# A change to a kernel

A Trainium2 kernel in Tile. Each change is traced through the code before it is run; then its result is given, and at the end why.

## The inputs

From the reference program:

~~~python
D_MODEL = 1024
BATCH = 1
SEQ = 2048
DEPTH = 1
MIX_WIDTH = D_MODEL
ATTN_HEAD_DIM = 64
ATTN_WIDTH = MIX_WIDTH // 2
ATTN_HEADS = ATTN_WIDTH // ATTN_HEAD_DIM
ATTN_KV_HEADS = ATTN_HEADS // 4
ATTN_KV_WIDTH = ATTN_KV_HEADS * ATTN_HEAD_DIM
WINDOW = 128
ATTN_BLOCK = 128
HGRN_KEY_DIM = 128
HGRN_WIDTH = MIX_WIDTH - ATTN_WIDTH
HGRN_HEADS = HGRN_WIDTH // HGRN_KEY_DIM
HGRN_VAL_DIM = HGRN_WIDTH // HGRN_HEADS
HGRN_KEY_WIDTH = HGRN_HEADS * HGRN_KEY_DIM
CHUNK = 64
IN_SPLITS = (ATTN_WIDTH, ATTN_KV_WIDTH, ATTN_KV_WIDTH, HGRN_KEY_WIDTH, HGRN_KEY_WIDTH, HGRN_WIDTH, HGRN_WIDTH)
IN_COLS = sum(IN_SPLITS)
IN_OFFSETS = tuple(int(s) for s in np.cumsum(IN_SPLITS)[:-1])
D_FF = ((8 * D_MODEL) // 3 + 255) // 256 * 256
CONV_WIDTH = 3
N_MOD = 6
EPS = 1e-6
kernel_name = "hymba_style_swa_sink_hgrn2_convffn_adaln"
_drawn_inputs = setup_inputs
def setup_inputs(seed: int = 0) -> dict:
    key = jax.random.key(seed)
    ks = jax.random.split(key, 18)
    f32 = jnp.float32
    def normal(k, shape, scale):
        return jax.random.normal(k, shape, f32) * scale
    def gain(k, shape):
        return 1.0 + 0.05 * jax.random.normal(k, shape, f32)
    return {
        "x": normal(ks[0], (BATCH, SEQ, D_MODEL), 1.0),
        "c": normal(ks[1], (BATCH, D_MODEL), 1.0),
        "ada_w": normal(ks[2], (DEPTH, D_MODEL, N_MOD * D_MODEL), 0.5 * D_MODEL ** -0.5),
        "ada_b": normal(ks[3], (DEPTH, N_MOD * D_MODEL), 0.02),
        "mix_norm_g": gain(ks[4], (DEPTH, D_MODEL)),
        "w_in": normal(ks[5], (DEPTH, D_MODEL, IN_COLS), D_MODEL ** -0.5),
        "b_in": normal(ks[6], (DEPTH, IN_COLS), 0.02),
        "attn_sinks": normal(ks[7], (DEPTH, ATTN_HEADS), 0.5),
        "attn_out_g": gain(ks[8], (DEPTH, ATTN_WIDTH)),
        "hgrn_lb_logits": normal(ks[9], (DEPTH + 1, HGRN_KEY_WIDTH), 0.5),
        "hgrn_out_g": gain(ks[10], (DEPTH, HGRN_WIDTH)),
        "w_out": normal(ks[11], (DEPTH, MIX_WIDTH, D_MODEL), MIX_WIDTH ** -0.5),
        "ffn_norm_g": gain(ks[12], (DEPTH, D_MODEL)),
        "w_up": normal(ks[13], (DEPTH, D_MODEL, 2 * D_FF), D_MODEL ** -0.5),
        "conv_w": normal(ks[14], (DEPTH, CONV_WIDTH, D_FF), CONV_WIDTH ** -0.5),
        "conv_b": normal(ks[15], (DEPTH, D_FF), 0.02),
        "w_down": normal(ks[16], (DEPTH, D_FF, D_MODEL), D_FF ** -0.5),
        "final_norm_g": gain(ks[17], (D_MODEL,)),
    }
def setup_inputs(seed=0):
    import zlib
    import numpy as np
    out = dict(_drawn_inputs(seed))
    spreads = {}
    factors = {'mix_norm_g': 4.266,
     'b_in': 4.078,
     'attn_sinks': 200.0,
     'attn_out_g': 25.741,
     'hgrn_lb_logits': 8.0,
     'hgrn_out_g': 7.74,
     'ffn_norm_g': 4.108,
     'conv_b': 26.143}
    for name, (base, spread) in spreads.items():
        noise = np.random.default_rng([zlib.crc32(name.encode()), seed]).standard_normal(out[name].shape)
        drawn = base * np.exp(spread * noise) if base else spread * noise
        out[name] = __import__('jax').numpy.asarray(drawn.astype(out[name].dtype))
    for name, factor in factors.items():
        out[name] = (out[name] * factor).astype(out[name].dtype)
    return out
~~~

## The kernel

This version passes the check below. Parts that the changes do not touch are left out, as marked.

~~~python
from contextlib import ExitStack
import concourse.bass as bass
import concourse.tile as tile
from concourse import mybir
from concourse.masks import make_identity
from concourse._compat import with_exitstack
F32 = mybir.dt.float32
F32R = mybir.dt.float32r
I32 = mybir.dt.int32
U32 = mybir.dt.uint32
AF = mybir.ActivationFunctionType
ALU = mybir.AluOpType
# ... lines 13 to 15 left out
P = 128
D = 1024
KT = D // P
T = 2048
NB = T // P
EPS = 1e-6
GT = 512
NG = T // GT
BPG = GT // P
HT = 1024
# ... lines 26 to 29 left out
def kernel_body(ctx, tc, x, c, ada_w, ada_b, mix_norm_g, w_in, b_in, attn_sinks, attn_out_g,
# ... lines 31 to 33 left out
    V, S, G, TE, SY = nc.vector, nc.scalar, nc.gpsimd, nc.tensor, nc.sync
# ... lines 35 to 37 left out
    wout_v = w_out[0].rearrange("(k p) n -> p k n", p=P)
    wup_v = w_up[0].rearrange("(k p) n -> p k n", p=P)
    wdn_v = w_down[0]
    const = ctx.enter_context(tc.tile_pool(name="const", bufs=1))
    dram = ctx.enter_context(tc.tile_pool(name="dram", bufs=1, space=DRAM))
    psp = ctx.enter_context(tc.tile_pool(name="psp", bufs=1, space=PSUM))
    mix_d = [dram.tile([P, BPG, KT, P], F32, name=f"mix_d{i}") for i in range(NG)]
    x1_d = [dram.tile([P, D], F32, name=f"x1_d{i}") for i in range(NB)]
    h2_d = [dram.tile([P, KT, HT], F32, name=f"h2_d{i}") for i in range(T // HT)]
    act_d = [[dram.tile([P, HT], F32, name=f"act_d{i}_{ff}") for ff in range(NFF)] for i in range(T // HT)]
    mod_d = dram.tile([16, P], F32, name="mod_d")
    BANKS = {"mm": 3, "hg": 2, "at": 2, "tp": 1}
    def bank(name, tag):
        return psp.tile([P, 512], F32, tag=tag, bufs=BANKS[tag], name=name)
    turn = [0]
    def spare(name, tags=("hg", "hg", "at", "at")):
        turn[0] += 1
        return bank(name, tags[turn[0] % len(tags)])
    wp = ctx.enter_context(tc.tile_pool(name="wp", bufs=3))
# ... lines 57 to 63 stand in the diff
    V.memset(ones, 1.0)
    mhalf = const.tile([P, 8], F32, name="mhalf")
    V.memset(mhalf, -0.5)
    cols = const.tile([P, 208], F32, name="cols")
    names = {}
    def load_rows(eng, dst, specs, base):
        r = 0
        for nm, src, n, view in specs:
            d = dst[r:r + n, :]
            if view is not None:
# ... lines 74 to 80 left out
    def col(nm, i=0, n=1):
# ... lines 82 to 85 left out
    def mod_piece(raw, t, ps, eng):
        if eng is TE:
            n, rhs = KT, cond
        else:
            eng.tensor_tensor(out=raw, in0=raw, in1=cond.unsqueeze(2).broadcast_to([P, KT, P]), op=ALU.mult)
            for n in (4, 2):
                eng.tensor_tensor(out=raw[:, 0:n, :], in0=raw[:, 0:n, :], in1=raw[:, n:2 * n, :], op=ALU.add)
            rhs = ones
        for k in range(n):
            TE.matmul(ps[:, 0:1], lhsT=raw[:, k, :], rhs=rhs[:, k:k + 1], start=k == 0, stop=k == n - 1)
        V.tensor_tensor(out=modc[:, t:t + 1], in0=ps[:, 0:1], in1=col("ada_b", t), op=ALU.add)
    def mod_ab(slot, gname, shift0, scale0, k0, n):
        ks_ = slice(k0, k0 + n)
        V.scalar_tensor_tensor(out=abm[:, slot, ks_], in0=modc[:, scale0 + k0:scale0 + k0 + n], scalar=1.0,
                               in1=col(gname, k0, n), op0=ALU.add, op1=ALU.mult)
        V.tensor_copy(out=abm[:, slot + 1, ks_], in_=modc[:, shift0 + k0:shift0 + k0 + n])
    def rstd_of(pool, ss, n, width, nm):
        v = pool.tile([P, n], F32, tag="rs_v", bufs=4, name=f"rv_{nm}")
        G.tensor_scalar(out=v, in0=ss, scalar1=1.0 / width, scalar2=EPS, op0=ALU.mult, op1=ALU.add)
        r = pool.tile([P, n], F32, tag="rs_r", bufs=4, name=f"rr_{nm}")
        G.tensor_tensor(out=r, in0=v, in1=mhalf[:, 0:n], op=ALU.pow)
        return r
    def split(src, hi, lo, hi_eng=None, lo_eng=None):
        if hi_eng is V:
            V.tensor_copy(out=hi, in_=src)
        else:
            S.activation(hi, src, AF.Copy)
        (lo_eng or V).tensor_tensor(out=lo, in0=src, in1=hi.bitcast(F32), op=ALU.subtract)
    def norm_rows(pool, xt, nm, tag, bufs):
        ss = pool.tile([P, 2], F32, tag="ss", bufs=4, name=f"ss_{nm}")
        for i in range(2):
            junk = pool.tile([P, 512], F32, tag=tag, bufs=bufs, name=f"junk_{nm}_{i}")
            S.activation(junk, xt[:, i * 512:(i + 1) * 512], AF.Square, accum_out=ss[:, i:i + 1])
        V.tensor_tensor(out=ss[:, 0:1], in0=ss[:, 0:1], in1=ss[:, 1:2], op=ALU.add)
        return rstd_of(pool, ss[:, 0:1], 1, D, nm)
    def modulate_k(pool, xn, slot, k, hhi, hlo, nm, tag, bufs, ps, hi_eng=None):
        for b in range(BPG):
            TE.transpose(ps[:, b * P:(b + 1) * P], xn[b][:, k * P:(k + 1) * P], ident)
        hf = pool.tile([P, GT], F32, tag=tag, bufs=bufs, name=f"hf_{nm}_{k}")
        S.activation(hf, ps, AF.Identity, scale=abm[:, slot, k:k + 1], bias=abm[:, slot + 1, k:k + 1])
        split(hf, hhi[:, k, :], hlo[:, k, :], hi_eng)
    def mm3(ps, lh, ll, rh, rl, first, last):
# ... lines 128 to 136 stand in the diff
        rA = su.tile([P, P], F32, name="rA")
        rc = su.tile([KT, P], F32, name="rc")
        SY.dma_start(out=rc, in_=rows_of(c[0]))
        nA = load_rows(S, rA, [
            ("ada_b", rows_of(ada_b[0]), 48, None),
            ("mix_g", rows_of(mix_norm_g[0]), 8, None),
            ("b_in", rows_of(b_in[0]), 22, None),
        ], 0)
        psC = bank("rowsC", "tp")
        TE.transpose(psC[:, 0:KT], rc, ident[0:KT, 0:KT])
        cond = const.tile([P, KT], F32, name="cond")
        S.activation(cond, psC[:, 0:KT], AF.Sigmoid)
        V.tensor_tensor(out=cond, in0=psC[:, 0:KT], in1=cond, op=ALU.mult)
# ... lines 150 to 156 stand in the diff
            ada0[t] = su.tile([P, KT, P], F32, tag="ada0", bufs=8, name=f"ada0_{t}")
            SY.dma_start(out=ada0[t], in_=ada_v[:, :, t * P:(t + 1) * P])
        xs += [load_x(b) for b in range(BPG)]
        load_ada0(KT)
        load_ada0(0)
        psA = bank("rowsA", "tp")
# ... lines 163 to 169 stand in the diff
                V.tensor_scalar(out=t, in0=t, scalar1=r, scalar2=None, op0=ALU.mult)
        def new_h(nm):
            return (hp_.tile([P, KT, GT], F32R, tag="hhi", name=f"hhi_{nm}"),
                    hp_.tile([P, KT, GT], F32R, tag="hlo", name=f"hlo_{nm}"))
        def load_w(c0, nm):
            r = w_raw([P, KT, P], nm)
            SY.dma_start(out=r, in_=win_v[:, :, c0:c0 + P])
            w = w_tiles([P, KT, P], nm)
            split(r, w[0], w[1])
            return w
        def load_wi(pp, nm):
            c0 = 1792 + pp * 256
            ws = []
            for q in range(2):
                r = w_raw([P, 4, 256], f"{nm}_{q}")
                SY.dma_start(out=r, in_=win_v[:, 4 * q:4 * q + 4, c0:c0 + 256])
                w = w_tiles([P, 4, 256], f"{nm}_{q}")
                split(r, w[0], w[1])
                ws.append(w)
            return ws
        def load_wq(pp, nm):
            ws = [w_tiles([P, KT, P], f"{nm}_{jj}") for jj in range(2)]
            for q in range(2):
                kq = slice(4 * q, 4 * q + 4)
                r = w_raw([P, 4, 2, P], f"{nm}_{q}")
                for kvg in range(2):
                    c0 = kvg * 256 + pp * P
                    SY.dma_start(out=r[:, :, kvg, :], in_=win_v[:, kq, c0:c0 + P])
                for jj in range(2):
                    wh, wl = (t[:, kq, :].rearrange("p k (g e) -> p k g e", g=2) for t in ws[jj])
                    split(r[:, :, :, jj * 64:(jj + 1) * 64], wh, wl)
            return ws
        units = []
        for g in range(NG):
            def add(key, fn, a):
                units.append(((g,) + key, fn, a, f"w{g}_" + "_".join(str(e) for e in key)))
# ... lines 206 to 218 left out
            for h in range(4):
                add(("hg", h), load_w, 2304 + h * P)
        index = {u[0]: n for n, u in enumerate(units)}
        loaded = []
        def weights(*key, ahead=2):
            n = index[key]
            while len(loaded) < min(n + 1 + ahead, len(units)):
                _, fn, a, nm = units[len(loaded)]
                loaded.append(fn(a, nm))
# ... lines 228 to 231 left out
        for i, c0 in enumerate(first_cols):
            r = w_raw([P, KT, P], f"w0_{i}")
            SY.dma_start(out=r, in_=win_v[:, :, c0:c0 + P])
            if i < 2:
                w = w_tiles([P, KT, P], f"w0_{i}")
            else:
                w = (su.tile([P, KT, P], F32R, name=f"w0h_{i}"), su.tile([P, KT, P], F32R, name=f"w0l_{i}"))
            split(r, w[0], w[1], lo_eng=G if i % 2 else V)
            w0.append(w)
        for b in range(BPG):
            norm_x(xs[b], b)
        hh = new_h("0")
        ps0 = [bank(f"ps0_{i}", "mm" if i < 3 else "hg") for i in range(4)]
        def first_mod(k):
            if k > 0:
                load_ada0(KT + k)
                load_ada0(k)
            mod_piece(ada0[KT + k], KT + k, bank(f"mod_ps{KT + k}", "at"), V)
# ... lines 250 to 256 stand in the diff
        for k in range(KT):
            if k + 1 < KT:
                first_h(k + 1)
            if k + 2 < KT:
                first_mod(k + 2)
            for i in range(4):
                mm3(ps0[i], w0[i][0][:, k, :], w0[i][1][:, k, :], hh[0][:, k, :], hh[1][:, k, :], k == 0, k == KT - 1)
        weights(0, "i", 0, ahead=0)
        rB = su.tile([P, P], F32, name="rB")
        nB = load_rows(SY, rB, [
# ... lines 267 to 274 left out
        psB = bank("rowsB", "tp")
        TE.transpose(psB[:, 0:nB], rB[0:nB, :], ident[0:nB, 0:nB])
        V.tensor_copy(out=cols[:, nA:nA + nB], in_=psB[:, 0:nB])
        lbt = su.tile([P, 4, 4], F32, name="lbt")
        V.tensor_tensor(out=lbt[:, 0, :], in0=col("lb", 0, 4), in1=col("lb", 4, 4), op=ALU.max)
        V.tensor_tensor(out=lbt[:, 1, :], in0=col("lb", 0, 4), in1=lbt[:, 0, :], op=ALU.subtract)
        V.tensor_tensor(out=lbt[:, 2, :], in0=col("lb", 4, 4), in1=lbt[:, 0, :], op=ALU.subtract)
        S.activation(lbt[:, 1:3, :], lbt[:, 1:3, :], AF.Exp)
        V.tensor_tensor(out=lbt[:, 2, :], in0=lbt[:, 1, :], in1=lbt[:, 2, :], op=ALU.add)
        V.reciprocal(out=lbt[:, 2, :], in_=lbt[:, 2, :])
        lbc = m1.tile([P, 4], F32, name="lbc")
        V.tensor_tensor(out=lbc, in0=lbt[:, 1, :], in1=lbt[:, 2, :], op=ALU.mult)
        omc = m1.tile([P, 4], F32, name="omc")
        V.tensor_scalar(out=omc, in0=lbc, scalar1=-1.0, scalar2=1.0, op0=ALU.mult, op1=ALU.add)
        sink = m1.tile([P, 8], F32, name="sink")
        SY.dma_start(out=sink, in_=attn_sinks[0].partition_broadcast(P))
        nsink = m1.tile([P, 8], F32, name="nsink")
        V.tensor_scalar(out=nsink, in0=sink, scalar1=-1.0, scalar2=None, op0=ALU.mult)
        bi_bc = m1.tile([P, 512], F32, name="bi_bc")
        SY.dma_start(out=bi_bc, in_=b_in[0, 1792:2304].partition_broadcast(P))
        ip = su.tile([P, P], I32, name="ip")
        G.iota(ip, pattern=[[0, P]], base=0, channel_multiplier=1)
        it = su.tile([P, P], I32, name="it")
        G.iota(it, pattern=[[1, P]], base=0, channel_multiplier=0)
        ix = su.tile([P, P], I32, name="ix")
        V.tensor_tensor(out=ix, in0=ip, in1=it, op=ALU.bitwise_xor)
        fx = su.tile([P, P], F32, name="fx")
        V.tensor_copy(out=fx, in_=ix)
        fp = su.tile([P, P], F32, name="fp")
        V.tensor_copy(out=fp, in_=ip)
        ft = su.tile([P, P], F32, name="ft")
        V.tensor_copy(out=ft, in_=it)
        mc_q = m1.tile([P, P], U32, name="mc_q")
        V.tensor_tensor(out=mc_q, in0=ft, in1=fp, op=ALU.is_le)
        mc_s = m1.tile([P, P], F32, name="mc_s")
        V.tensor_tensor(out=mc_s, in0=fp, in1=ft, op=ALU.is_le)
        mp_s = m1.tile([P, P], F32, name="mp_s")
        V.tensor_tensor(out=mp_s, in0=fp, in1=ft, op=ALU.is_gt)
        up_s = su.tile([P, P], F32, name="up_s")
# ... lines 314 to 320 stand in the diff
        def bc4(m):
# ... lines 322 to 327 stand in the diff
        def mod_end():
            for k in range(KT):
                mod_ab(2, "ffn_g", 24, 32, k, 1)
            gp = bank("gates_t", "tp")
            TE.transpose(gp[0:8, 0:P], modc[:, 16:24], ident)
            TE.transpose(gp[0:8, P:2 * P], modc[:, 40:48], ident)
            grow = m1.tile([8, 2, P], F32, name="grow")
            V.tensor_copy(out=grow, in_=gp[0:8, 0:2 * P].rearrange("p (a b) -> p a b", a=2))
            for i in range(2):
                SY.dma_start(out=mod_d[8 * i:8 * i + 8, :], in_=grow[:, i, :])
        for g in range(NG):
            hhi, hlo = hh
# ... lines 340 to 346 stand in the diff
                        mod_end()
            def proj(w, name):
                ps = bank(name, "mm")
                for k in range(KT):
                    mm3(ps, w[0][:, k, :], w[1][:, k, :], hhi[:, k, :], hlo[:, k, :], k == 0, k == KT - 1)
                return ps
            def proj_i():
                i_tok = mt.tile([P, BPG, 512], F32, tag="i_tok", bufs=1, name=f"itok_{g}")
                for pp in range(2):
                    ws = weights(g, "i", pp)
                    for bp in range(2):
                        ps = bank(f"ps_i{g}_{pp}_{bp}", "mm").rearrange("p (a b) -> p a b", a=2)
# ... lines 359 to 365 left out
                        V.tensor_tensor(out=i_tok[:, 2 * bp:2 * bp + 2, cs], in0=ps,
                                        in1=bi_bc[:, cs].unsqueeze(1).broadcast_to([P, 2, 256]), op=ALU.add)
                return i_tok
            def proj_attn():
                ps = proj(weights(g, "k", 0), f"ps_k{g}")
# ... lines 371 to 377 stand in the diff
                    TE.transpose(ps[:, b * P:(b + 1) * P], vT[:, b * P:(b + 1) * P], ident)
                v_tok = mt2.tile([P, BPG, P], F32, tag="v_tok", name=f"vtok_{g}")
                V.tensor_copy(out=v_tok, in_=ps.rearrange("p (a b) -> p a b", a=BPG))
                qT = []
                for pp in range(2):
                    ws = weights(g, "qp", pp)
                    for jj in range(2):
                        j = 2 * pp + jj
                        ps = proj(ws[jj], f"ps_q{g}_{j}")
                        t = mt2.tile([P, GT], F32, tag=f"qT{j}", bufs=1, name=f"qT_{g}_{j}")
                        S.activation(t, ps, AF.Identity, bias=col("qb", j))
                        qT.append(t)
                return qT, kT, v_tok
            def attention(qT, kT, v_tok):
                st_, cm, osbs = {}, {}, {}
                def scores(u):
                    b, kvg = divmod(u, 2)
                    gb = g * BPG + b
# ... lines 396 to 398 left out
                    comb = mt2.tile([P, 4, P], F32, tag="comb", name=f"comb_{nm}")
                    if gb == 0:
                        V.memset(comb, NEG)
                    else:
                        kp = vk_prev[1] if b == 0 else kT[:, (b - 1) * P:b * P]
                        ps = bank(f"scp_{nm}", "at")
# ... lines 405 to 407 left out
                        S.activation(comb, ps.rearrange("p (a b) -> p a b", a=4), AF.Copy)
# ... lines 409 to 419 left out
                    for j in range(4):
                        S.activation(comb[:, j, :], comb[:, j, :], AF.Exp, bias=st[:, 1, j:j + 1], scale=0.125,
                                     accum_out=st[:, 3, j:j + 1])
# ... lines 423 to 426 left out
                def values(u):
# ... lines 428 to 447 left out
                    if kvg == 0:
                        osbs[b] = mt2.tile([P, 8, 64], F32, tag="osb", name=f"osb_{gb}")
                    V.tensor_tensor(out=osbs[b][:, hs, :], in0=ops,
                                    in1=st_[u][:, 4, :].unsqueeze(2).broadcast_to([P, 4, 64]), op=ALU.mult)
                def finish(b):
                    gb = g * BPG + b
                    osf = osbs[b].rearrange("p h e -> p (h e)")
                    sqa = mt2.tile([P, 512], F32, tag="sqa", bufs=1, name=f"sqa_{gb}")
                    ss = mt2.tile([P, 1], F32, tag="ss", bufs=4, name=f"ssa_{gb}")
                    S.activation(sqa, osf, AF.Square, accum_out=ss)
                    r = rstd_of(mt2, ss, 1, 512, f"a{gb}")
                    V.tensor_scalar(out=osf, in0=osf, scalar1=r, scalar2=None, op0=ALU.mult)
                    pst = bank(f"att_t{gb}", "at")
                    for k in range(4):
                        TE.transpose(pst[:, k * P:(k + 1) * P], osf[:, k * P:(k + 1) * P], ident)
                    mo = mt2.tile([P, 4, P], F32, tag="mo", name=f"mo_{gb}")
                    V.tensor_tensor(out=mo, in0=pst.rearrange("p (a b) -> p a b", a=4),
                                    in1=col("ag", 0, 4).unsqueeze(2).broadcast_to([P, 4, P]), op=ALU.mult)
                    SY.dma_start(out=mix_d[g][:, b, 0:4, :], in_=mo)
                n = 2 * BPG
                scores(0)
                for u in range(n):
# ... lines 470 to 472 left out
                    if u % 2 == 0 and u > 0:
                        finish(u // 2 - 1)
                finish(BPG - 1)
                vk_prev[:] = [v_tok[:, BPG - 1, :], kT[:, GT - P:GT]]
            qs, ks, fs, ats, on, kts, tots = {}, {}, {}, {}, {}, {}, {}
# ... lines 478 to 484 stand in the diff
            def hg_q(h, ps):
                qs[h] = gate_mul(mt, ps, col("b_in", 6 + h), "q", 4, f"q{g}_{h}")
            def hg_f(h, ps):
                f = mt.tile([P, GT], F32, tag="f", name=f"f_{g}_{h}")
                S.activation(f, ps, AF.Sigmoid, bias=col("b_in", 10 + h))
                V.tensor_scalar(out=f, in0=f, scalar1=omc[:, h:h + 1], scalar2=lbc[:, h:h + 1], op0=ALU.mult,
                                op1=ALU.add)
                k = mt.tile([P, GT], F32, tag="K", bufs=2, name=f"K_{g}_{h}")
                V.tensor_scalar(out=k, in0=f, scalar1=-1.0, scalar2=1.0, op0=ALU.mult, op1=ALU.add)
                fs[h], ks[h] = f, k
            def hg_scores(hs_):
                for h in hs_:
                    ats[h] = mt.tile([P, 4, P], F32, tag="AT", name=f"AT_{g}_{h}")
                    tots[h] = fs[h]
                def full(h, label):
                    ps = bank(f"lv_{g}_{h}_{label}", "hg")
# ... lines 501 to 504 left out
                for h in hs_:
                    V.tensor_tensor(out=ats[h], in0=full(h, "d"), in1=bc4(ident), op=ALU.mult)
                    V.tensor_tensor(out=qs[h], in0=qs[h], in1=fs[h], op=ALU.mult)
                w = 1
                while w <= 64:
                    ns = GT // (2 * w)
# ... lines 511 to 544 left out
                    kts[h] = mt.tile([P, 4, P], F32, tag="KT", name=f"KT_{g}_{h}")
                    S.activation(kts[h], pst.rearrange("p (a b) -> p a b", a=4), AF.Copy)
            def hg_state(hs_):
# ... lines 548 to 565 left out
                for h in hs_:
# ... lines 567 to 576 left out
                    on[h] = mt2.tile([P, 4, P], F32, tag="on", bufs=4, name=f"on_{nm}")
                    S.activation(on[h], ops, AF.Square)
                    ss = mt.tile([P, 4], F32, tag="ss4", bufs=4, name=f"ssh_{nm}")
# ... lines 580 to 582 left out
            def hg_out(h, ps):
                nm = f"{g}_{h}"
                gt = gate_mul(mt2, ps, col("b_in", 18 + h), "gt", 2, f"g{nm}")
                pst = bank(f"otp_{nm}", "tp")
                for cc in range(4):
                    TE.transpose(pst[:, cc * P:(cc + 1) * P], on[h][:, cc, :], ident)
                V.scalar_tensor_tensor(out=gt, in0=pst, scalar=col("hg", h), in1=gt, op0=ALU.mult, op1=ALU.mult)
                SY.dma_start(out=mix_d[g][:, :, 4 + h, :], in_=gt.rearrange("p (b t) -> p b t", b=BPG))
            def proj_h(fn, h, nm):
                fn(h, proj(weights(g, nm, h), f"ps_{nm}{g}_{h}"))
# ... lines 593 to 601 left out
            if g + 1 < NG:
                xs = [load_x((g + 1) * BPG + b) for b in range(BPG)]
                for b in range(BPG):
                    norm_x(xs[b], (g + 1) * BPG + b)
# ... lines 606 to 608 left out
            hg_state((0, 1))
            for h in range(2, 4):
                proj_h(hg_q, h, "hq")
                after()
                proj_h(hg_f, h, "hf")
                after()
# ... lines 615 to 620 stand in the diff
            weights(g, "hg", 0)
            attention(*qkv)
# ... lines 623 to 640 stand in the diff
        return bank(name, ring[turn[0] % len(ring)])
    def w4(name, dt=F32, n=D):
# ... lines 643 to 652 stand in the diff
        return t.rearrange("p k t -> p (k t)")
    def load_gate(i):
# ... lines 655 to 668 stand in the diff
        a = w_tiles([P, KT, P], f"m{b}")
        split(r, a[0], a[1])
        xt = w4(f"x1_{b}")
        SY.dma_start(out=xt, in_=x_v[b * P:(b + 1) * P, :])
        return a, xt
    def norm_block(b, xt):
# ... lines 675 to 683 stand in the diff
            for kk in range(KH):
                k = i * KH + kk
                S.activation(hf[:, k * P:(k + 1) * P], ps[:, kk * P:(kk + 1) * P], AF.Identity,
                             scale=abm[:, 2, k:k + 1], bias=abm[:, 3, k:k + 1])
        t0 = (b % 8) * P
        SY.dma_start(out=h2_d[b // 8][:, :, t0:t0 + P], in_=hf.rearrange("p (k t) -> p k t", k=KT))
    T_OF = {"B11": 0, "B21": 1, "T2": 2, "T3": 3, "T1": 4, "T4": 5, "B22": 6}
# ... lines 691 to 697 stand in the diff
        rh = w_raw([P, 2, GT], f"th{hf_}_{k}")
        SY.dma_start(out=rh, in_=h2_d[hf_][:, KH + k, :].rearrange("p (c t) -> p c t", c=2))
        tt = s_tile(f"tt{hf_}_{k}")
        def put(key, src):
            split(src, tops[key][0][:, k, :], tops[key][1][:, k, :], lo_eng=lo_eng)
        eng.tensor_tensor(out=tt[:, 0, :], in0=rl[:, 1, :], in1=rl[:, 0, :], op=ALU.subtract)
        eng.tensor_tensor(out=tt[:, 1, :], in0=rh[:, 1, :], in1=tt[:, 0, :], op=ALU.subtract)
        if early:
            put("B11", rl[:, 0, :])
            put("B21", rh[:, 0, :])
            put("T2", tt[:, 1, :])
        if late:
            eng.tensor_tensor(out=rl[:, 1, :], in0=rh[:, 1, :], in1=rl[:, 1, :], op=ALU.subtract)
            put("T3", rl[:, 1, :])
            put("T1", tt[:, 0, :])
            eng.tensor_tensor(out=tt[:, 1, :], in0=rh[:, 0, :], in1=tt[:, 1, :], op=ALU.subtract)
            put("T4", tt[:, 1, :])
            put("B22", rh[:, 1, :])
    halo = gp_.tile([P, NFF, 2], F32, name="halo")
    V.memset(halo, 0.0)
    def prep_up(hf_, ff):
        return prep_up_sums(*prep_up_raw(hf_, ff))
    def prep_up_raw(hf_, ff):
        nm = f"{hf_}_{ff}"
        raw = []
        for which in range(2):
            r = w_raw([P, KT, P], f"wu{nm}_{which}")
            c0 = which * FF + ff * P
            SY.dma_start(out=r, in_=wup_v[:, :, c0:c0 + P])
            raw.append(r)
        ru, rv = (flat(r).rearrange("p (a n) -> p a n", a=2) for r in raw)
        wu = w_tiles([P, KT, P], f"wus{nm}")
        split(raw[0], wu[0], wu[1])
        st = s_tile(f"s{nm}")
        G.tensor_tensor(out=st[:, 0, :], in0=rv[:, 0, :], in1=rv[:, 1, :], op=ALU.add)
        G.tensor_tensor(out=rv[:, 0, :], in0=ru[:, 0, :], in1=rv[:, 0, :], op=ALU.subtract)
        G.tensor_tensor(out=st[:, 1, :], in0=st[:, 0, :], in1=ru[:, 0, :], op=ALU.subtract)
        wv = w_tiles([P, KT, P], f"wvs{nm}")
        split(raw[1], wv[0], wv[1])
        return nm, ru, st, wu, wv
    def prep_up_sums(nm, ru, st, wu, wv):
        ws = (sp.tile([P, KT, P], F32R, tag="sh", name=f"ws{nm}h"), sp.tile([P, KT, P], F32R, tag="sl", name=f"ws{nm}l"))
        split(st, flat(ws[0]).rearrange("p (a n) -> p a n", a=2), flat(ws[1]).rearrange("p (a n) -> p a n", a=2))
        G.tensor_tensor(out=st[:, 1, :], in0=ru[:, 1, :], in1=st[:, 1, :], op=ALU.subtract)
        w4_ = (sp.tile([P, KH, P], F32R, tag="s4h", name=f"w4{nm}h"), sp.tile([P, KH, P], F32R, tag="s4l", name=f"w4{nm}l"))
        split(st[:, 1, :], flat(w4_[0]), flat(w4_[1]))
        def part(w, i):
            return tuple(t[:, i * KH:(i + 1) * KH, :] for t in w)
# ... lines 746 to 749 left out
    def up(hf_, ff, ws, order):
        nm = f"{hf_}_{ff}"
        ub = w4(f"ub{nm}", n=2 + HT)
        vv = w4(f"v{nm}").rearrange("p (c t) -> p c t", c=2)
        u2 = w2(f"u2{nm}")
        uc = ub[:, 2:2 + HT].rearrange("p (c t) -> p c t", c=2)
# ... lines 756 to 761 stand in the diff
            (wh, wl), (th, tl) = ws[a], tops[b]
            ps = acc(f"ps_u{nm}_{pr}")
# ... lines 764 to 784 stand in the diff
        V.scalar_tensor_tensor(out=cc, in0=ub[:, 1:1 + HT], scalar=col("cw", NFF + ff), in1=cc, op0=ALU.mult,
                               op1=ALU.add)
        V.scalar_tensor_tensor(out=cc, in0=ub[:, 0:HT], scalar=col("cw", ff), in1=cc, op0=ALU.mult, op1=ALU.add)
        S.activation(cc, cc, AF.Silu)
        V.tensor_tensor(out=cc, in0=cc, in1=vv.rearrange("p c t -> p (c t)"), op=ALU.mult)
        SY.dma_start(out=act_d[hf_][ff], in_=cc)
    def prep_down(hf_, ch, ff, acts):
        nm = f"{hf_}_{ch}_{ff}"
        r = w_raw([P, D], f"wd{nm}")
        SY.dma_start(out=r, in_=wdn_v[ff * P:(ff + 1) * P, :])
        w = w_tiles([P, D], f"wds{nm}")
        if ff % 2 == 0:
            ra = w4(f"ar{nm}").rearrange("p (i t) -> p i t", i=2)
            for i in range(2):
                SY.dma_start(out=ra[:, i, :], in_=act_d[hf_][ff + i][:, ch * GT:(ch + 1) * GT])
            ah = w4(f"ah{nm}", F32R).rearrange("p (i t) -> p i t", i=2)
            al = w4(f"al{nm}", F32R).rearrange("p (i t) -> p i t", i=2)
            split(ra, ah, al)
            acts[:] = [ah, al]
        split(r, w[0], w[1])
        return w, (acts[0][:, ff % 2, :], acts[1][:, ff % 2, :])
    def down_mm(ps, unit, b4, first, last):
        (wh, wl), (ah, al) = unit
        bs = slice(b4 * P, (b4 + 1) * P)
# ... lines 809 to 830 stand in the diff
    pend = None
    for b in range(NB):
        if b + 2 < NB:
            mixes.append(load_mix(b + 2))
        (ah, al), xt = mixes[b]
        for nh in range(2):
            ps = acc(f"ps_o{b}_{nh}")
            for k in range(KT):
                wh, wl = (t[:, k % KH, :] for t in wo[nh][k // KH])
                mm3(ps, ah[:, k, :], al[:, k, :], wh, wl, k == 0, k == KT - 1)
# ... lines 841 to 863 stand in the diff
            if ff + 1 < NFF:
                ups = prep_up(hf_, ff + 1)
# ... lines 866 to 872 stand in the diff
            ps = []
            for b4 in range(BPG):
                ps.append([acc(f"ps_d{hf_}{ch}{b4}{nh}") if b4 * 2 + nh < 7 else bank(f"ps_d{hf_}{ch}{b4}{nh}", "tp")
                           for nh in range(2)])
            tail = 2
            for ff in range(NFF):
                if ff < NFF - tail:
                    for b4 in range(BPG):
                        down_mm(ps, units[ff], b4, ff == 0, False)
                if nxt < len(todo):
# ... lines 883 to 885 left out
                    u = prep_down(hf_, c_, f_, acts)
                    (units if c_ == ch else units_n).append(u)
                    nxt += 1
                elif hf_ == 0 and ff == NFF - 1:
                    ups = prep_up_raw(1, 0)
                if hf_ == 0 and ch == 1 and ff in (2, 6, 10, 14):
                    if ff == 2:
# ... lines 893 to 905 stand in the diff
                ups = prep_up_sums(*ups)
_INS = ['x', 'c', 'ada_w', 'ada_b', 'mix_norm_g', 'w_in', 'b_in', 'attn_sinks', 'attn_out_g', 'hgrn_lb_logits',
        'hgrn_out_g', 'w_out', 'ffn_norm_g', 'w_up', 'conv_w', 'conv_b', 'w_down', 'final_norm_g']
_OUTS = [((1, T, D), 'float32')]
def kernel(**inputs):
# ... lines 911 to 917 left out
    for name in _INS:
        a = _np.ascontiguousarray(inputs[name])
        arrays[f"in_{name}_dram"] = a
        args.append(nc.dram_tensor(f"in_{name}_dram", a.shape, _mybir.dt.from_np(a.dtype), kind="ExternalInput").ap())
    for i, (shape, dtype) in enumerate(_OUTS):
        dt = _mybir.dt.from_np(_np.dtype(dtype))
        args.append(nc.dram_tensor(f"out_{i}_dram", shape, dt, kind="ExternalOutput").ap())
# ... lines 925 to 929 left out
~~~

## The check

Each version is built for the chip and then run in the instruction-level simulator with its race detector on. The run must end, and the outputs must be finite and agree with the reference within bounds. A version can fail by a data race, a semaphore race, a deadlock, NaN or inf, wrong values, a read of memory that it has not written, or a refusal by the build. The simulator fills memory that was never written with NaN and refuses most reads of bytes that still belong to an earlier tile. Tile gives a tile its slot at its first write; tiles of one tag take their slots in the order in which the code first writes them, while other ready work may be reordered; a deadlock over slots is found when the kernel is built.

## Change 1, to the kernel above

~~~diff
--- before.py
+++ after.py
@@ -57,7 +57,7 @@
     def w_tiles(shape, nm):
         return (wp.tile(shape, F32R, tag="whi", name=f"{nm}h"), wp.tile(shape, F32R, tag="wlo", name=f"{nm}l"))
     def w_raw(shape, nm):
-        return wp.tile(shape, F32, tag="wraw", name=f"{nm}r")
+        return wp.tile(shape, F32, tag="wraw", bufs=4, name=f"{nm}r")
     ident = const.tile([P, P], F32, name="ident")
     make_identity(nc, ident)
     ones = const.tile([P, 2], F32, name="ones")
@@ -128,9 +128,20 @@
         TE.matmul(ps, lhsT=lh, rhs=rh, start=first, stop=False)
         TE.matmul(ps, lhsT=lh, rhs=rl, start=False, stop=False)
         TE.matmul(ps, lhsT=ll, rhs=rh, start=False, stop=last)
+    KH = KT // 2
+    def t_block(pool, i, nm):
+        return (pool.tile([P, KH, GT], F32R, tag=f"T{i}h", name=f"{nm}h"),
+                pool.tile([P, KH, GT], F32R, tag=f"T{i}l", name=f"{nm}l"))
+    def load_wout(pool, nh, kh):
+        w = t_block(pool, 3 + 2 * nh + kh, f"wo{nh}{kh}")
+        for q in range(2):
+            k0 = kh * KH + 2 * q
+            r = w_raw([P, 2, 512], f"wor{nh}{kh}{q}")
+            SY.dma_start(out=r, in_=wout_v[:, k0:k0 + 2, nh * 512:(nh + 1) * 512])
+            split(r, w[0][:, 2 * q:2 * q + 2, :], w[1][:, 2 * q:2 * q + 2, :], lo_eng=G if q else V)
+        return w
     with ExitStack() as mx:
         hp_ = mx.enter_context(tc.tile_pool(name="hp", bufs=1))
-        mt = mx.enter_context(tc.tile_pool(name="mt", bufs=2))
         m1 = mx.enter_context(tc.tile_pool(name="m1", bufs=1))
         setup = ExitStack()
         su = setup.enter_context(tc.tile_pool(name="su", bufs=1))
@@ -150,7 +161,7 @@
         xs = []
         ada0 = {}
         def load_x(b):
-            t = mt.tile([P, D], F32, tag="x", bufs=4, name=f"x_{b}")
+            t = (su if b < BPG else mt).tile([P, D], F32, tag="x", bufs=4, name=f"x_{b}")
             SY.dma_start(out=t, in_=x_v[b * P:(b + 1) * P, :])
             return t
         def load_ada0(t):
@@ -163,7 +174,7 @@
         TE.transpose(psA[:, 0:nA], rA[0:nA, :], ident[0:nA, 0:nA])
         V.tensor_copy(out=cols[:, 0:nA], in_=psA[:, 0:nA])
         def norm_x(t, b):
-            r = norm_rows(mt, t, f"x{b}", "ln", 3)
+            r = norm_rows(su if b < BPG else mt, t, f"x{b}", "ln", 3)
             if b < BPG:
                 S.activation(t, t, AF.Copy, scale=r)
             else:
@@ -250,7 +261,7 @@
             mod_piece(ada0[k], k, bank(f"mod_ps{k}", "at"), TE if k < 2 else G)
             mod_ab(0, "mix_g", 0, KT, k, 1)
         def first_h(k):
-            modulate_k(mt, xs, 0, k, hh[0], hh[1], "h0", "ln", 3, bank(f"tp0_{k}", "tp"))
+            modulate_k(su, xs, 0, k, hh[0], hh[1], "h0", "ln", 3, bank(f"tp0_{k}", "tp"))
         first_mod(0)
         first_h(0)
         first_mod(1)
@@ -314,7 +325,7 @@
         V.tensor_tensor(out=up_s, in0=ft, in1=fp, op=ALU.is_gt)
         lev = {}
         for h in (1, 2, 4, 8, 16):
-            t1 = su.tile([P, P], F32, name=f"lvt{h}")
+            t1 = su.tile([P, P], F32, tag="lvt", name=f"lvt{h}")
             V.scalar_tensor_tensor(out=t1, in0=fx, scalar=float(h), in1=up_s, op0=ALU.is_ge, op1=ALU.mult)
             lev[h] = m1.tile([P, P], U32, name=f"lev{h}")
             V.scalar_tensor_tensor(out=lev[h], in0=fx, scalar=float(2 * h), in1=t1, op0=ALU.is_lt, op1=ALU.mult)
@@ -322,6 +333,8 @@
             return m.unsqueeze(1).broadcast_to([P, 4, P])
         setup.close()
         mt2 = mx.enter_context(tc.tile_pool(name="mt2", bufs=2, reuse_waits="tile"))
+        hgp = ExitStack()
+        mt = hgp.enter_context(tc.tile_pool(name="mt", bufs=2, side="right", reuse_waits="tile"))
         scar = {}
         vk_prev = [None, None]
         defer = list(range(16, 48))
@@ -340,7 +353,7 @@
             def after():
                 if defer:
                     t = defer.pop(0)
-                    raw = mt2.tile([P, KT, P], F32, tag="ada", bufs=1, name=f"ada_{t}")
+                    raw = mt.tile([P, KT, P], F32, tag="ada", bufs=1, name=f"ada_{t}")
                     SY.dma_start(out=raw, in_=ada_v[:, :, t * P:(t + 1) * P])
                     mod_piece(raw, t, bank(f"mod_ps{t}", "tp"), V)
                     if not defer:
@@ -371,7 +384,7 @@
                 kT = mt2.tile([P, GT], F32, tag="kT", name=f"kT_{g}")
                 S.activation(kT, ps, AF.Identity, bias=col("b_in", 4))
                 ps = proj(weights(g, "v", 0), f"ps_v{g}")
-                vT = mt.tile([P, GT], F32, tag="vT", bufs=1, name=f"vT_{g}")
+                vT = mt2.tile([P, GT], F32, tag="vT", bufs=1, name=f"vT_{g}")
                 S.activation(vT, ps, AF.Identity, bias=col("b_in", 5))
                 ps = bank(f"vtp_{g}", "tp")
                 for b in range(BPG):
@@ -478,7 +491,7 @@
             def gate_mul(pool, ps, bcol, tag, bufs, nm):
                 a = pool.tile([P, GT], F32, tag=tag, bufs=bufs, name=f"a_{nm}")
                 S.activation(a, ps, AF.Identity, bias=bcol)
-                sg = mt.tile([P, GT], F32, tag="sg", bufs=2, name=f"s_{nm}")
+                sg = mt2.tile([P, GT], F32, tag="sg", bufs=2, name=f"s_{nm}")
                 S.activation(sg, ps, AF.Sigmoid, bias=bcol)
                 G.tensor_tensor(out=a, in0=a, in1=sg, op=ALU.mult)
                 return a
@@ -615,6 +628,9 @@
             weights(g, "k", 0)
             hg_scores((2, 3))
             hg_state((2, 3))
+            if g + 1 == NG:
+                hgp.close()
+                tb = ctx.enter_context(tc.tile_pool(name="tb", bufs=1, side="right", reuse_waits="tile"))
             after()
             qkv = proj_attn()
             after()
@@ -623,18 +639,18 @@
             for h in range(4):
                 proj_h(hg_out, h, "hg")
                 after()
+                if g + 1 == NG and h == 1:
+                    wo = [[load_wout(tb, nh, kh) for kh in range(2)] for nh in range(2)]
             if g + 1 < NG:
                 hh = new_h(f"{g + 1}")
                 for k in range(KT):
                     modulate_k(mt, xs, 0, k, hh[0], hh[1], f"h{g + 1}", "ln", 3, bank(f"tp{g + 1}_{k}", "tp"), V)
         assert not defer
     ta = ctx.enter_context(tc.tile_pool(name="ta", bufs=1, reuse_waits="tile"))
-    tb = ctx.enter_context(tc.tile_pool(name="tb", bufs=1, reuse_waits="tile"))
     sp = ctx.enter_context(tc.tile_pool(name="sp", bufs=1, reuse_waits="tile"))
     gp_ = ctx.enter_context(tc.tile_pool(name="gp", bufs=1, reuse_waits="tile"))
     wk = ctx.enter_context(tc.tile_pool(name="wk", bufs=1, reuse_waits="tile"))
     mod_f = mod_d.rearrange("r e -> (r e)")
-    KH = KT // 2
     ring = ("mm", "hg", "at", "mm", "hg", "at", "mm")
     def acc(name):
         turn[0] += 1
@@ -643,10 +659,6 @@
         return wk.tile([P, n], dt, tag="w4", bufs=6, name=name)
     def w2(name):
         return wk.tile([P, GT], F32, tag="w2", bufs=2, name=name)
-    def t_block(i, nm):
-        pool = ta if i < 3 else tb
-        return (pool.tile([P, KH, GT], F32R, tag=f"T{i}h", name=f"{nm}h"),
-                pool.tile([P, KH, GT], F32R, tag=f"T{i}l", name=f"{nm}l"))
     def s_tile(nm):
         return sp.tile([P, 2, KH * P], F32, tag="s", name=nm)
     def flat(t):
@@ -655,14 +667,6 @@
         t = gp_.tile([P, D], F32, tag="gate", name=f"gate{i}")
         SY.dma_start(out=t, in_=mod_f[i * D:(i + 1) * D].partition_broadcast(P))
         return t
-    def load_wout(nh, kh):
-        w = t_block(3 + 2 * nh + kh, f"wo{nh}{kh}")
-        for q in range(2):
-            k0 = kh * KH + 2 * q
-            r = w_raw([P, 2, 512], f"wor{nh}{kh}{q}")
-            SY.dma_start(out=r, in_=wout_v[:, k0:k0 + 2, nh * 512:(nh + 1) * 512])
-            split(r, w[0][:, 2 * q:2 * q + 2, :], w[1][:, 2 * q:2 * q + 2, :], lo_eng=G if q else V)
-        return w
     def load_mix(b):
         r = w_raw([P, KT, P], f"mr{b}")
         SY.dma_start(out=r, in_=mix_d[b // BPG][:, b % BPG, :, :])
@@ -675,9 +679,11 @@
         r = norm_rows(wk, xt, f"f{b}", "w2", 2)
         xn = w4(f"xn{b}")
         V.tensor_scalar(out=xn, in0=xt, scalar1=r, scalar2=None, op0=ALU.mult)
+        return b, xn
+    def turn_block(b, xn):
         hf = w4(f"hf{b}")
         for i in range(2):
-            ps = bank(f"tpg{b}_{i}", "tp")
+            ps = acc(f"tpg{b}_{i}")
             for kk in range(KH):
                 k = i * KH + kk
                 TE.transpose(ps[:, kk * P:(kk + 1) * P], xn[:, k * P:(k + 1) * P], ident)
@@ -691,7 +697,8 @@
     tops = {}
     def new_t(hf_, keys):
         for key in keys:
-            tops[key] = t_block(T_OF[key], f"t{hf_}_{key}")
+            i = T_OF[key]
+            tops[key] = t_block(ta if i < 3 else tb, i, f"t{hf_}_{key}")
     def build_t(hf_, k, early, late, eng=G, lo_eng=V):
         rl = w_raw([P, 2, GT], f"tl{hf_}_{k}")
         SY.dma_start(out=rl, in_=h2_d[hf_][:, k, :].rearrange("p (c t) -> p c t", c=2))
@@ -756,6 +763,14 @@
         V.tensor_copy(out=ub[:, 0:2], in_=halo[:, ff, :])
         def add(dst, ps, other):
             V.tensor_tensor(out=dst, in0=ps, in1=other, op=ALU.add)
+        sums = [("s1", (1,), lambda d: S.activation(u2, d[1], AF.Copy)),
+                ("c11", ("s1", 2), lambda d: add(uc[:, 0, :], d[2], u2)),
+                ("u2", ("c11", 6), lambda d: add(u2, d[6], u2)),
+                ("u3", ("u2", 7), lambda d: add(vv[:, 0, :], d[7], u2)),
+                ("c22", ("u3", 5), lambda d: add(vv[:, 1, :], d[5], vv[:, 0, :])),
+                ("u4", ("u3", 5), lambda d: add(u2, d[5], u2)),
+                ("c21", ("c22", 4), lambda d: add(vv[:, 0, :], d[4], vv[:, 0, :])),
+                ("c12", ("u4", 3), lambda d: add(uc[:, 1, :], d[3], u2))]
         done = {}
         for pr in order:
             a, b = PRODUCTS[pr]
@@ -764,21 +779,10 @@
             for k in range(KH):
                 mm3(ps, wh[:, k, :], wl[:, k, :], th[:, k, :], tl[:, k, :], k == 0, k == KH - 1)
             done[pr] = ps
-            if pr == 1:
-                S.activation(u2, ps, AF.Copy)
-            elif pr == 2:
-                add(uc[:, 0, :], ps, u2)
-            elif pr == 3:
-                add(uc[:, 1, :], ps, u2)
-            elif pr == 4:
-                add(vv[:, 0, :], ps, vv[:, 0, :])
-            elif pr == 5:
-                add(vv[:, 1, :], ps, vv[:, 0, :])
-                add(u2, ps, u2)
-            if pr in (2, 6) and 2 in done and 6 in done:
-                add(u2, done[6], u2)
-            if pr in (2, 6, 7) and 2 in done and 6 in done and 7 in done:
-                add(vv[:, 0, :], done[7], u2)
+            for key, needs, fn in sums:
+                if key not in done and all(n in done for n in needs):
+                    fn(done)
+                    done[key] = True
         V.tensor_copy(out=halo[:, ff, :], in_=ub[:, HT:HT + 2])
         cc = w4(f"cc{nm}")
         S.activation(cc, ub[:, 2:2 + HT], AF.Identity, scale=col("cw", 2 * NFF + ff), bias=col("cb", ff))
@@ -809,22 +813,29 @@
         for nh in range(2):
             ns = slice(nh * 512, (nh + 1) * 512)
             mm3(ps[b4][nh], ah[:, bs], al[:, bs], wh[:, ns], wl[:, ns], first, last)
-    def finish(hf_, b, ps, x2):
+    def finish(b, ps, x2, before_up):
+        ts = []
+        for nh in range(2):
+            ts.append(w2(f"t{b}_{nh}"))
+            V.tensor_tensor(out=ts[nh], in0=ps[nh], in1=gate[:, nh * 512:(nh + 1) * 512], op=ALU.mult)
         for nh in range(2):
             ns = slice(nh * 512, (nh + 1) * 512)
-            t = w2(f"t{b}_{nh}")
-            V.tensor_tensor(out=t, in0=ps[nh], in1=gate[:, ns], op=ALU.mult)
-            V.tensor_tensor(out=x2[:, ns], in0=t, in1=x2[:, ns], op=ALU.add)
-        r = norm_rows(wk, x2, f"o{b}", "w2", 2)
+            V.tensor_tensor(out=x2[:, ns], in0=ts[nh], in1=x2[:, ns], op=ALU.add)
+        ss = wk.tile([P, 1], F32, tag="ss1", bufs=4, name=f"sso{b}")
+        junk = w4(f"junk{b}") if before_up else s_tile(f"junk{b}").rearrange("p a n -> p (a n)")
+        S.activation(junk, x2, AF.Square, accum_out=ss)
+        r = rstd_of(wk, ss, 1, D, f"o{b}")
         V.scalar_tensor_tensor(out=x2, in0=x2, scalar=r, in1=fin_g, op0=ALU.mult, op1=ALU.mult)
         SY.dma_start(out=out_v[b * P:(b + 1) * P, :], in_=x2)
-    def load_x2(b):
-        t = sp.tile([P, D], F32, tag=("sh", "sl")[b % 2], name=f"x2_{b}")
+    def load_x2(b, before_up):
+        if b % BPG < 2 or not before_up:
+            t = sp.tile([P, D], F32, tag=("sh", "sl")[b % 2], name=f"x2_{b}")
+        else:
+            t = w4(f"x2_{b}")
         SY.dma_start(out=t, in_=x1_d[b])
         return t
     mixes = [load_mix(0)]
     gate = load_gate(0)
-    wo = [[load_wout(nh, kh) for kh in range(2)] for nh in range(2)]
     mixes.append(load_mix(1))
     fin_g = gp_.tile([P, D], F32, name="fin_g")
     SY.dma_start(out=fin_g, in_=final_norm_g.partition_broadcast(P))
@@ -841,23 +852,22 @@
             ns = slice(nh * 512, (nh + 1) * 512)
             t = w2(f"ot{b}_{nh}")
             V.tensor_tensor(out=t, in0=ps, in1=gate[:, ns], op=ALU.mult)
-            G.tensor_tensor(out=xt[:, ns], in0=t, in1=xt[:, ns], op=ALU.add)
+            V.tensor_tensor(out=xt[:, ns], in0=t, in1=xt[:, ns], op=ALU.add)
         SY.dma_start(out=x1_d[b], in_=xt)
-        if pend is not None:
-            norm_block(*pend)
-        pend = (b, xt)
+        prev, pend = pend, norm_block(b, xt)
+        if prev is not None:
+            turn_block(*prev)
         if b == 9:
             new_t(0, ("B11", "B21", "T2"))
         if 10 <= b < 14:
             build_t(0, b - 10, True, False)
-    norm_block(*pend)
     new_t(0, ("T3", "T1", "T4", "B22"))
     ups = prep_up(0, 0)
     for k in range(KH):
-        build_t(0, k, False, True)
+        build_t(0, k, False, True, V)
     gate = load_gate(1)
-    order0 = (1, 6, 2, 7, 5, 4, 3)
-    order1 = (1, 7, 2, 6, 5, 4, 3)
+    order = (1, 7, 2, 6, 5, 4, 3)
+    orders = {(0, 0): (1, 6, 2, 7, 5, 4, 3), (1, 0): (1, 7, 2, 4, 6, 5, 3)}
     for hf_ in range(T // HT):
         for ff in range(NFF):
             cur = ups
@@ -866,7 +876,9 @@
             else:
                 acts = []
                 units = [prep_down(hf_, 0, f, acts) for f in range(2)]
-            up(hf_, ff, cur, order0 if ff == 0 and hf_ == 0 else order1)
+            up(hf_, ff, cur, orders.get((hf_, ff), order))
+            if hf_ == 0 and ff == 0:
+                turn_block(*pend)
         todo = [(ch, ff) for ch in range(2) for ff in range(NFF)]
         nxt = 2
         for ch in range(2):
@@ -893,13 +905,14 @@
                         new_t(1, tuple(T_OF))
                     build_t(1, (ff - 2) // 4, True, True)
             b0 = hf_ * 8 + ch * BPG
-            x2s = [load_x2(b0), load_x2(b0 + 1)]
+            before_up = hf_ == 0 and ch == 1
+            x2s = [load_x2(b0 + i, before_up) for i in range(2)]
             for b4 in range(BPG):
                 for ff in range(NFF - tail, NFF):
                     down_mm(ps, units[ff], b4, False, ff == NFF - 1)
-                finish(hf_, b0 + b4, ps[b4], x2s[b4])
+                finish(b0 + b4, ps[b4], x2s[b4], before_up)
                 if b4 + 2 < BPG:
-                    x2s.append(load_x2(b0 + b4 + 2))
+                    x2s.append(load_x2(b0 + b4 + 2, before_up))
             if ch == 0:
                 units = units_n
             elif hf_ == 0:
~~~

### Trace

1. Hunks, in diff order.
- `w_raw`: `bufs=4`, so tag `wraw` in `wp` goes from 3 to 4 slots of 4096 bytes.
- `KH`, `t_block` and `load_wout` move up and take a pool; `mt` is no longer opened at that point.
- `load_x`, `norm_x` and `first_h` use `su` for blocks 0 to 3. `lvt{h}` becomes one tag, `lvt`.
- After `setup.close()`, `mt` opens on the right inside `hgp`. `ada` moves to `mt`; `vT` and `sg` move to `mt2`.
- In the last group `hgp.close()` runs, `tb` opens on the right, and `wo` loads after `h == 1`. The old openings and loads go.
- `norm_block` splits off `turn_block`, which uses `acc` banks instead of `tp`. `new_t` picks its pool.
- `up`: an `if` chain becomes the table `sums`.
- `finish`/`load_x2`: new `junk`, `ss1`, and `w4` use under `before_up`.
- Block loop: V replaces G for the residual add; `pend` holds `xn`; block 15 is turned after `up(0, 0)`. `build_t` uses V late; `orders` is a dict.

2. `wraw` and the tail-phase space.
Bytes per partition:
- const: 512+32+32+832+32+128+192 = 1760.
- `wp`: 10 × 4096 = 40960.
- `ta`: 6 × 8192 = 49152. `tb`: 8 × 8192 = 65536.
- `sp`: 3 × 4096 + 2 × 2048 = 16384.
- `gp`: 192 + 8192 = 8384.
- `wk`: 6 × 4128 + 2 × 2048 + 4 × 128 = 29376, with `ss1` counted.

The sum is 211552. The Trainium skill's SBUF page gives 224 KiB less 16 KiB of scratch, about 208 KiB. The total fits by about 1,200 bytes.

3. Does the last group fit with `tb` beside `mt2`?
const, `wp`, `hp` (32768) and the printed `m1` tags (about 7300) make about 82800; `tb` brings 148300. Printed `mt2` tags come to about 49500, leaving about 15000 for tiles in left-out lines (`st`, the value-side tiles, any state). That total cannot be formed exactly; the printed part fits. The middle groups print about 59900 in `mt`, leaving about 21000.

4. Is `mt` read before it exists?
`(su if b < BPG else mt)` evaluates `mt` only for b >= 4, and `load_x(4)` comes inside the `g` loop, after `mt` opens. All `first_h` calls use `su` and precede `setup.close()`. `x` has four slots in `su` for four blocks. `ln` has three slots; each `hf` is dead after its own split, each junk after its own Square. `lvt` with one slot is written and then read by the next V instruction, so each trip finds the previous one finished through Tile's dependency. This closes.

5. Is `mt` used after `hgp.close()`?
The `after()` that follows the close would write `mt.tile(... tag="ada")`. `defer` has 32 entries. Printed calls per group are four in the `range(2, 4)` loop, two around `proj_attn` and four in the `hg` loop: at least 10. Groups 0 to 2 take 30, and the four before the close in group 3 exceed the two left. `if defer:` is false by then, and `mod_end` has run. `vT`, `sg`, `gt` and `on` are in `mt2`. `modulate_k(mt, ...)` is under `if g + 1 < NG`. `norm_x` runs before the close. No printed line touches `mt` later.

6. Does closing order break the stack, or `tb` overwrite live `mt` bytes?
The right side holds only `mt`, which is closed before `tb` opens. The left side then closes in `mx` order. `tb` has `reuse_waits="tile"`, so its first writes wait only for the old `mt` tiles on their own bytes, whose accessors are all earlier in the code. At `h == 1`, `weights(3, "hg", 1)` with `ahead=2` has already loaded through `hg` 3, so `load_wout` stands behind no unwritten weight tile. Its eight `wraw` tiles each die at their split.

7. `w4` in the block loop, six slots.
First writes: x0, x1, x2, xn0, x3, xn1, hf0, x4, xn2, hf1, ...
At xn2 the live tiles are x2, x3, x4, xn1 and hf0; xn0 was freed by `turn_block(0)`. Would a strict rotation block xn2 on x2? The old order x0, x1, x2, x3, xn0, hf0, x4, xn1 would then have blocked xn1 on x1, which xn1 itself reads, so slots come from a free pool. Six fit. Later trips hold five or six, with `hf` leaving by its own store.

8. Is block 15 turned too late?
`turn_block(15)` writes `h2_d[1]`. `build_t(0, ...)` reads `h2_d[0]`, blocks 0 to 7, and block 7 is turned in trip 8, before trip 10. `build_t(1, ...)` comes in the down phase, after `up(0, 0)`. xn15 holds one `w4` slot beside `ub`, `v` and `cc`; hf15 makes five.

9. PSUM rings.
Any seven consecutive `acc` calls take three `mm`, two `hg` and two `at`, whatever the phase, so an `up` holds distinct banks, and so do the seven of the down phase plus `tp`. `turn_block` only shifts the phase and frees its banks by its own ScalarE reads.

10. The table `sums`, by hand.
- Order (1,7,2,6,5,4,3): 1 gives u2=p1; 7 waits; 2 gives C11=p1+p2; 6 gives u2=p1+p6, then vv0=p7+u2; 5 gives vv1=p5+vv0, u2+=p5; 4 gives vv0+=p4; 3 gives C12=p3+u2. These match the old results.
- (1,6,2,7,...): 6 waits for `c11`; the same pass over the list then runs `u2`.
- (1,7,2,4,6,5,3): 7 and 4 wait; 6 runs `u2`, `u3`; 5 runs `c22`, `u4`, then `c21`, so vv0 is read for `c22` before `c21` changes it. 3 ends it.

String and integer keys cannot collide. Each add has one PSUM operand, which the skill's PSUM page allows VectorE.

11. `finish` slots.
`ts` takes both `w2` slots, and both die in the adds. Without `before_up`, `junk` is the `s` tile flattened to 1024 elements; no `st` is held then: `prep_up_raw(1, 0)` is reached only at hf 0, ch 1, ff 21 (nxt is 44 after ff 19). In that case `before_up` is true and `junk` is in `w4`: ah, al, x2_2, x2_3 and a junk make five of six. `sh` and `sl` serve blocks 0 and 1 and are taken by `prep_up_sums` only after the finishes. The fourth `whi` there waits for unit 20, whose tail matmuls need no result of that prep. `ss1` is written whole by `accum_out` before `rstd_of` reads it.

12. T tags.
`wo` uses 3 to 6 in `tb`; `new_t` at b == 9 takes 0 to 2 in `ta`, and 3 to 6 only after block 15's matmuls. `build_t` on V writes SBUF from SBUF, legal there. The V residual add is likewise SBUF with SBUF, and its store follows by dependency.

13. Forecast.
No fault was found. The riskiest access is `wo` written into bytes just left by `mt`; it is closed by Tile's wait for the users of the old `mt` tiles on those bytes, which `reuse_waits="tile"` keeps, and by `defer` being empty before the close. What remains open is the space of left-out tiles in `mt2` and `mt`, and the tail fit of about 1,200 bytes. The version is expected to pass.

Verdict before the run: it passes the check (chance of passing: 82 in 100).

### Result

The version passed the check.

## Why change 1 passed

A near version deadlocked:

~~~text
DeadlockException: Deadlock detected!
Tile ws1_0h_14851 (needed by I-14853, InstActivation from kernel.py::112) is waiting for a slot of tag 'sh' of pool 'sp' (bufs=1); all of that tag's slots are held by x2_4_14735.
Tile junk4_14758 (needed by I-14759, InstActivation from kernel.py::825) is waiting for a slot of tag 's' of pool 'sp' (bufs=1); all of that tag's slots are held by s1_0_14727.
Tile wu1_2_1r_14998 (needed by I-14999, InstDMACopy from kernel.py::733) is waiting for a slot of tag 'wraw' of pool 'wp' (bufs=4); all of that tag's slots are held by wu1_0_0r_14719, wu1_1_0r_14860, wu1_1_1r_14862, wu1_2_0r_14996.
[cut]
~~~

From that version to this one:

~~~diff
--- before.py
+++ after.py
@@ -814,5 +814,5 @@
             ns = slice(nh * 512, (nh + 1) * 512)
             mm3(ps[b4][nh], ah[:, bs], al[:, bs], wh[:, ns], wl[:, ns], first, last)
-    def finish(hf_, b, ps, x2):
+    def finish(b, ps, x2, before_up):
         ts = []
         for nh in range(2):
@@ -823,10 +823,11 @@
             V.tensor_tensor(out=x2[:, ns], in0=ts[nh], in1=x2[:, ns], op=ALU.add)
         ss = wk.tile([P, 1], F32, tag="ss1", bufs=4, name=f"sso{b}")
-        S.activation(s_tile(f"junk{b}"), x2.rearrange("p (a n) -> p a n", a=2), AF.Square, accum_out=ss)
+        junk = w4(f"junk{b}") if before_up else s_tile(f"junk{b}").rearrange("p a n -> p (a n)")
+        S.activation(junk, x2, AF.Square, accum_out=ss)
         r = rstd_of(wk, ss, 1, D, f"o{b}")
         V.scalar_tensor_tensor(out=x2, in0=x2, scalar=r, in1=fin_g, op0=ALU.mult, op1=ALU.mult)
         SY.dma_start(out=out_v[b * P:(b + 1) * P, :], in_=x2)
-    def load_x2(b):
-        if b % BPG < 2:
+    def load_x2(b, before_up):
+        if b % BPG < 2 or not before_up:
             t = sp.tile([P, D], F32, tag=("sh", "sl")[b % 2], name=f"x2_{b}")
         else:
@@ -864,5 +865,5 @@
     ups = prep_up(0, 0)
     for k in range(KH):
-        build_t(0, k, False, True)
+        build_t(0, k, False, True, V)
     gate = load_gate(1)
     order = (1, 7, 2, 6, 5, 4, 3)
@@ -905,11 +906,12 @@
                     build_t(1, (ff - 2) // 4, True, True)
             b0 = hf_ * 8 + ch * BPG
-            x2s = [load_x2(b0), load_x2(b0 + 1)]
+            before_up = hf_ == 0 and ch == 1
+            x2s = [load_x2(b0 + i, before_up) for i in range(2)]
             for b4 in range(BPG):
                 for ff in range(NFF - tail, NFF):
                     down_mm(ps, units[ff], b4, False, ff == NFF - 1)
-                finish(hf_, b0 + b4, ps[b4], x2s[b4])
+                finish(b0 + b4, ps[b4], x2s[b4], before_up)
                 if b4 + 2 < BPG:
-                    x2s.append(load_x2(b0 + b4 + 2))
+                    x2s.append(load_x2(b0 + b4 + 2, before_up))
             if ch == 0:
                 units = units_n
~~~

The easiest place to break is the end of `hf_ == 0`, `ch == 1`. `nxt` starts at 2 and reaches 44 in that pass after `ff` 19, so at `ff` 21 `ups = prep_up_raw(1, 0)` first-writes `s1_0` into the only slot of tag `s`, before any `finish` of the pass. That slot is free only once `prep_up_sums` has read `st`.

In the near version `finish` asked for `s_tile(f"junk{b}")`. The message shows the ring: `junk4` waits for `s`, held by `s1_0`; `ws1_0h`, written by `prep_up_sums`, waits for `sh`, held by `x2_4`. `x2_4` cannot be released before its scaling by `r`, which needs the Square that writes `junk4`. The `wraw` line is likely a consequence: `wu1_0_0r` is still read through `ru` in `prep_up_sums`.

Here `junk = w4(f"junk{b}") if before_up else ...` with `before_up = hf_ == 0 and ch == 1` takes the junk out of the ring in exactly that pass. The six `w4` slots then hold at most `ah`, `al`, two late `x2` tiles and a junk. Elsewhere `s` holds no pending `st`. The deciding rule, that a slot is handed on only when its holder is released and a slot cycle fails the build, comes from the message and Tile's allocation.

On a chip. No chip run of this version is shown, and a pass in the simulator leaves that open.

The trace in hindsight. The forecast was right. Step 11 decided it: `nxt` at 44 after `ff` 19, `st` pending, junk in `w4`. One slip there: "x2_2, x2_3" should be `x2_6` and `x2_7`, since `b0` is 4 in that pass; the count of five of six stands. Step 13 ranked `wo` over old `mt` bytes as riskiest, whereas the near failure lay in step 11's slots. Recounted and sound: 211552 bytes with about 1,200 spare, 10 printed `after()` calls per group, and the three orders through `sums`. Steps 2 and 3 rested partly on left-out shapes or tiles; the pass settles those space doubts.

To carry over. When a prefetch writes a single-slot tag before a loop that also wants scratch, list what must run to release that slot; if that work needs a tile which the loop still holds, the scratch cannot wait for that slot: taking it from another tag, as here, is one cure.
